# A change to a kernel

A Trainium2 kernel in raw Bass. Each change is traced through the code before it is run; then its result is given, and at the end why.

## The inputs

From the reference program:

~~~python
D_MODEL = 1024
BATCH = 1
SEQ = 512
DEPTH = 2
CHUNK = 64
N_A_LAYERS = DEPTH // 2
N_B_LAYERS = DEPTH - N_A_LAYERS
A_HEADS = 8
A_DQK = D_MODEL // 16
A_DV = D_MODEL // 8
A_QK = A_HEADS * A_DQK
A_V = A_HEADS * A_DV
A_IN = 2 * A_QK + 2 * A_V + 2 * A_HEADS
B_HEADS = 16
B_DH = D_MODEL // B_HEADS
B_DIM = B_HEADS * B_DH
LEFT_CHUNKS = 8
BAND = (LEFT_CHUNKS + 1) * CHUNK
MAX_REL = 256
N_REL = 2 * MAX_REL + 1
D_FF = -(-8 * D_MODEL // (3 * 256)) * 256
EPS = 1e-6
NEG_INIT = -1e30
DEPTH_2 = 1
HEAD_DIM = 64
DA_HEADS = 4
DA_QK = DA_HEADS * 2 * HEAD_DIM
DA_V = DA_HEADS * 2 * HEAD_DIM
NA_HEADS = 8
NA_W = NA_HEADS * HEAD_DIM
GRID_W = 64
NA_ROWS = 8
NA_COLS = 16
Q_BLOCK = 128
D_FF_2 = int(math.ceil(8 * D_MODEL / 3 / 256) * 256)
IN_COLS = 2 * DA_QK + DA_V + 3 * NA_W + 2 * D_MODEL
NEG = -1e30
_drawn_inputs = setup_inputs
def setup_inputs(seed=0):
    out = dict(first_inputs(seed))
    for name, value in second_inputs(seed + 1).items():
        if name != "x":
            out[name + "_2"] = value
    return out
def setup_inputs(seed=0):
    import zlib
    import numpy as np
    out = dict(_drawn_inputs(seed))
    spreads = {}
    factors = {'b_rel_bias': 3.807,
     'kv_norm_g': 3.245,
     'lambda_q1_2': 8.0,
     'subln_w_2': 3.631,
     'rpb_2': 4.007,
     'post_mix_w_2': 3.373,
     'pre_ffn_w_2': 3.435,
     'post_ffn_w_2': 4.84}
    for name, (base, spread) in spreads.items():
        noise = np.random.default_rng([zlib.crc32(name.encode()), seed]).standard_normal(out[name].shape)
        drawn = base * np.exp(spread * noise) if base else spread * noise
        out[name] = __import__('jax').numpy.asarray(drawn.astype(out[name].dtype))
    for name, factor in factors.items():
        out[name] = (out[name] * factor).astype(out[name].dtype)
    return out
~~~

## The kernel

This version passes the check below. Parts that the changes do not touch are left out, as marked.

~~~python
import math
from contextlib import ExitStack
import concourse.bass as bass
from concourse import mybir
F32 = mybir.dt.float32
F32R = mybir.dt.float32r
ACT = mybir.ActivationFunctionType
ALU = mybir.AluOpType
P = 128
S = 512
D = 1024
DT = D // P
TT = S // P
EPS = 1e-6
CHUNK = 64
A_HEADS, A_DQK, A_DV = 8, 64, 128
# ... lines 17 to 27 left out
UP = 1.0 / SCALE
# ... lines 29 to 34 stand in the diff
class Stage:
    def __init__(self, kind, blocks, kt=DT):
        self.kind, self.blocks, self.kt = kind, blocks, kt
        self.elems = {"merge": None, "down": kt * P}.get(kind, SLOT)
def plan():
    st = {}
    def add(name, kind, blocks, kt=DT, squares=False):
        st[name] = Stage(kind, blocks, kt)
        st[name].squares = squares
# ... lines 44 to 60 left out
        for half, kt in enumerate(HALVES):
# ... lines 62 to 67 left out
        x.b0, x.h0, x.r0, x.m0, x.s0 = b, h, r, m, s
# ... lines 69 to 97 left out
def build(nc, x, a_w_in, a_b_gate, a_g_head, a_w_out, b_w_q, b_rel_bias, b_w_o, kv_norm_g, w_kv,
# ... lines 99 to 101 left out
    st = plan()
    att = attentions()
    with ExitStack() as ctx:
        def sem(name):
            return ctx.enter_context(nc.semaphore(name))
        def sb(name, shape, dt=F32):
# ... lines 108 to 120 stand in the diff
        wh = sb("wh", [P, 2, SLOT], F32R)
        wl = sb("wl", [P, 2, SLOT], F32R)
        res = sb("res", [P, DT, S])
        xh = sb("xh", [P, DT, S], F32R)
        xl = sb("xl", [P, DT, S], F32R)
# ... lines 126 to 128 left out
        def at(name, kb, shape, dt=F32):
            return nc.alloc_sbuf_tensor_at(name, shape, dt, offset=region_base + int(kb * KB))
        work = at("work", 64, [P, 4, S])
# ... lines 132 to 137 stand in the diff
        rpsrc = at("rpsrc", 54, [NA_HEADS * 15, 31])
# ... lines 139 to 141 left out
        qk = at("qk", 0, [P, DT, S])
        va = at("va", 16, [P, TT, D])
        og = at("og", 32, [P, DT, S])
        pt = at("pt", 48, [P, 2, 4, S])
        wg = at("wg", 73, [P, DT, 16])
        wgh = at("wgh", 74, [P, DT, 16], F32R)
        wgl = at("wgl", 75, [P, DT, 16], F32R)
        gi = at("gi", 76, [16, S])
# ... lines 150 to 163 left out
        brow = at("brow", 102.25, [16, 1])
        bk = at("bk", 0, [P, DT, S])
        bv = at("bv", 16, [P, TT, D])
        bq = at("bq", 32, [P, DT, S])
        relt = at("relt", 72, [P, B_HEADS, S])
        cva = at("cva", 16, [P, TT, 512])
        qkb = at("qkb", 24, [P, DT, S])
        cvb = at("cvb", 40, [P, TT, 512])
# ... lines 172 to 180 left out
        psum = ctx.enter_context(nc.psum_tensor("psum", [P, 8, S], F32))
        ext_dram = nc.dram_tensor("ext_scratch", [B_HEADS, EXT], F32, kind="Internal").ap()
        rp_dram = nc.dram_tensor("rp_scratch", [NA_HEADS * 15, RPW], F32, kind="Internal").ap()
        w_loaded = [sem("w_loaded0"), sem("w_loaded1")]
# ... lines 185 to 196 stand in the diff
        rpt_in, rpt_ready = [sem("rpt_in0"), sem("rpt_in1")], sem("rpt_ready")
        const = sem("const")
        gain_t, gain_out, gain_ready = sem("gain_t"), sem("gain_out"), sem("gain_ready")
        xt_done, xt_out = sem("xt_done"), sem("xt_out")
        wg_hi, wg_lo, g_done, g_step, g_act = sem("wg_hi"), sem("wg_lo"), sem("g_done"), sem("g_step"), sem("g_act")
# ... lines 202 to 204 left out
        a_den, a_abs, a_step, a_sq, a_ss, a_ln, a_rs, a_gated, a_hi, a_lo = (
            sem(n) for n in ("a_den", "a_abs", "a_step", "a_sq", "a_ss", "a_ln", "a_rs", "a_gated", "a_hi", "a_lo"))
        s_done, s_biased, s_exp, s_inv, s_prob = (sem(n) for n in ("s_done", "s_biased", "s_exp", "s_inv", "s_prob"))
        t_done, t_out, pv_done, y_hi, y_lo = (sem(n) for n in ("t_done", "t_out", "pv_done", "y_hi", "y_lo"))
# ... lines 209 to 225 stand in the diff
        def _(sp):
            def sources(name, i):
                s = st[name]
# ... lines 229 to 311 left out
            sp.dma_start(rp_dram, rppad[:, :]).then_inc(tab_out, 16)
            sp.wait_ge(tab_out, 32)
            load(st["A_qk"], "A_qk", 1, 0)
# ... lines 315 to 322 stand in the diff
            for t in range(TT):
                sp.wait_ge(ot_out, 2 * (t + 1))
# ... lines 325 to 327 left out
        def _(pool):
# ... lines 329 to 358 left out
            pool.wait_ge(a_mask, A_HEADS * TT)
# ... lines 360 to 365 stand in the diff
                pool.wait_ge(rpt_in[h % 2], 32 * (h // 2 + 1))
# ... lines 367 to 371 left out
        def _(act):
            def split(pair, b, par, n):
                act.wait_ge(w_loaded[par], (pair + 1) * 32)
# ... lines 375 to 424 stand in the diff
                    if s.kind == "merge":
# ... lines 426 to 433 stand in the diff
                finish(last, 1)
# ... lines 435 to 456 stand in the diff
                    if t < r.units:
# ... lines 458 to 482 left out
                    if which == "DA" and 0 <= u < r.units and u % TT == TT - 1:
                        act.wait_ge(d_ss, u // TT + 1)
                        nc.scalar.activation(datmp[:, 0, :], psum[:, 2 + (r.y0 + u // TT) % 2, :], ACT.Ln,
                                             bias=eps[:, 1:2]).then_inc(d_ln, 1)
                        act.wait_ge(d_ln, u // TT + 1)
                        nc.scalar.activation(datmp[:, 0, :], datmp[:, 0, :], ACT.Exp, scale=-0.5).then_inc(d_rs, 1)
# ... lines 489 to 495 stand in the diff
            nc.scalar.activation(lam[0:1, 2:4], lam[0:1, 0:2], ACT.Exp).then_inc(lam_exp, 1)
            for t in range(DT):
# ... lines 498 to 503 stand in the diff
            split(0, 0, 0, SLOT)
# ... lines 505 to 522 stand in the diff
            for h in range(A_HEADS + 2):
                if h < A_HEADS:
                    act.wait_ge(a_mrow, h + 1)
# ... lines 526 to 540 left out
                if 1 <= h <= A_HEADS:
# ... lines 542 to 544 left out
                    if h >= 2:
# ... lines 546 to 571 stand in the diff
            softmax("NA", ybh)
# ... lines 573 to 584 stand in the diff
        @block.vector
        def _(dve):
# ... lines 587 to 591 left out
            def add_square(event, t, buf):
                dve.wait_ge(tile_sq, t + 8 * event + 1)
                dve.wait_ge(ss_zero, event + 1)
# ... lines 595 to 626 stand in the diff
                    if f == 2 and half == 0:
                        vec.tensor_copy(r, ps[:, 0:1, :]).then_inc(block_out, 1)
# ... lines 629 to 640 stand in the diff
                dve.wait_ge(block_out, b + 1)
                vec.tensor_tensor(work[:, 2, :], work[:, 0, :], work[:, 1, :], ALU.add).then_inc(m_sum, 1)
# ... lines 643 to 652 stand in the diff
                    if s.kind == "merge":
# ... lines 654 to 661 stand in the diff
                finish(last, 1)
            def norm_scale(k):
                dve.wait_ge(norm_root, k + 1)
# ... lines 665 to 684 stand in the diff
                    if t < r.units:
# ... lines 686 to 756 left out
            vec.tensor_scalar(gains[:, 0:GHEAD], gains[:, 0:GHEAD], math.sqrt(D), None, ALU.mult).then_inc(gain_ready, 1)
            vec.tensor_scalar(gains[:, GHEAD:BGATE2], gains[:, GHEAD:BGATE2], math.sqrt(A_DV), None,
# ... lines 759 to 764 stand in the diff
                vec.tensor_tensor_reduce(lrow[0:1, 2 * i, :], lrow[0:1, 2 * i, :], lrow[0:1, 2 * i + 1, :], 1.0, 0.0,
                                         ALU.mult, ALU.add, lam[0:1, i:i + 1]).then_inc(lam_step, 1)
# ... lines 767 to 769 left out
            vec.tensor_scalar(lam[0:1, 4:5], lam[0:1, 4:5], -LAMBDA_INIT, None, ALU.add).then_inc(lam_step, 1)
# ... lines 771 to 803 stand in the diff
# ... lines 804 to 827 left out
                if h >= 2:
                    e = h - 2
# ... lines 830 to 860 stand in the diff
                                     op0=ALU.mult, op1=ALU.min).then_inc(absd_scaled, 1)
            softmax("DA", yah, yal)
# ... lines 863 to 888 stand in the diff
            def three(out, a_hi, a_lo, b_hi, b_lo, start, stop):
                mm(out, a_hi, b_lo, start=start, stop=False)
                mm(out, a_lo, b_hi, start=False, stop=False)
                return mm(out, a_hi, b_hi, start=False, stop=stop)
# ... lines 893 to 903 left out
            def multiply(name, b, par, first):
                s = st[name]
                pe.wait_ge(w_lo, b + 1)
                if not isinstance(b, int) or b >= 2:
# ... lines 908 to 913 stand in the diff
# ... lines 914 to 944 left out
            def merge(b, par):
# ... lines 946 to 948 left out
                for a in range(2):
                    inh, inl = (xh, xl) if par == 0 else ((yah, yal), (ybh, ybl))[a]
                    for k in range(kt):
                        c = (a * kt + k) * P
# ... lines 953 to 959 stand in the diff
                    with nc.tensor.Fori(0, s.blocks // 2) as j:
                        merge(s.b0 + 2 * j, 0)
# ... lines 962 to 967 stand in the diff
                    multiply(name, s.b0 + 3, 1, False)
                elif s.blocks > 4:
                    with nc.tensor.Fori(1, s.blocks // 2) as j:
                        multiply(name, s.b0 + 2 * j, 0, False)
# ... lines 972 to 982 stand in the diff
# ... lines 983 to 1027 left out
            for k in range(DT):
                if k >= 2:
                    pe.wait_ge(xt_out, k - 1)
                for t in range(TT):
# ... lines 1032 to 1052 stand in the diff
            for h in range(A_HEADS + 2):
                if h < A_HEADS:
# ... lines 1055 to 1070 left out
                if 1 <= h <= A_HEADS:
# ... lines 1072 to 1078 left out
                    for t in range(TT):
                        last = mm(psum[:, 2 + e % 2, t * P:S], ones[:, :], pt[:, e % 2, t, 0:S - t * P],
# ... lines 1081 to 1102 stand in the diff
                    lambda h, k: cva[:, k, h * P:(h + 1) * P])
            softmax("NA", lambda h, m: half(qkb, h), lambda h, m: half(qkb, h, 4),
# ... lines 1105 to 1115 stand in the diff
                    pe.wait_ge(ot_out, i - 1)
# ... lines 1117 to 1139 left out
~~~

## The check

Each version is built for the chip and then run in the instruction-level simulator with its race detector on. The run must end, and the outputs must be finite and agree with the reference within bounds. A version can fail by a data race, a semaphore race, a deadlock, NaN or inf, wrong values, a read of memory that it has not written, or a refusal by the build. The simulator fills memory that was never written with NaN and refuses most reads of bytes that still belong to an earlier tile.

## Change 1, to the kernel above

~~~diff
--- before.py
+++ after.py
@@ -29,6 +29,7 @@
 SLOT = 8 * 256
 (MIX0, FFN0, KVN, MIX1, FFN1, FINAL, PREMIX, POSTMIX, PREFFN, POSTFFN) = (8 * i for i in range(10))
 GHEAD, BGATE2, SUBLN, NGAIN = 80, 88, 104, 105
+FINPRE = NGAIN
 EXT = 640
 RPW = 127
 NRO = 14
@@ -108,13 +109,14 @@
             return ctx.enter_context(nc.sbuf_tensor(name, shape, dt))
         ident = sb("ident", [P, P])
         ones = sb("ones", [P, P])
-        gains = sb("gains", [P, NGAIN])
+        gains = sb("gains", [P, NGAIN + DT])
         ss = sb("ss", [P, S])
         rs = sb("rs", [P, S])
         rowmax = sb("rowmax", [P, P])
         rowsum = sb("rowsum", [P, P])
         rowinv = sb("rowinv", [P, P])
         lam = sb("lam", [P, 8])
+        rst = sb("rst", [P, TT, 8])
         namask = sb("namask", [P, GRID_W])
         eps = sb("eps", [P, 2])
         stage = sb("stage", [P, 2, SLOT])
@@ -132,6 +134,9 @@
         hidh = at("hidh", 0, [P, 12, S], F32R)
         hidl = at("hidl", 24, [P, 12, S], F32R)
         acc = at("acc", 48, [P, DT, S])
+        ss2 = at("ss2", 48, [P, S])
+        x2h = at("x2h", 72, [P, DT, S], F32R)
+        x2l = at("x2l", 88, [P, DT, S], F32R)
         xin = at("xin", 0, [P, TT, D])
         extsrc = at("extsrc", 48, [B_HEADS, N_REL])
         ext = at("ext", 51, [B_HEADS, EXT])
@@ -185,12 +190,14 @@
         w_hi, w_lo = sem("w_hi"), sem("w_lo")
         mm_done = sem("mm_done")
         block_out = sem("block_out")
-        n_full, n_hi, n_lo = sem("n_full"), sem("n_hi"), sem("n_lo")
+        n_hi, n_lo = sem("n_hi"), sem("n_lo")
         norm_sum = sem("norm_sum")
         norm_root, norm_rs, ss_zero = sem("norm_root"), sem("norm_rs"), sem("ss_zero")
         sq_src, tile_sq, ss_added = sem("sq_src"), sem("tile_sq"), sem("ss_added")
-        h_sig, h_act, h_hi, h_lo = sem("h_sig"), sem("h_act"), sem("h_hi"), sem("h_lo")
-        m_a, m_sum, m_hi, m_lo = sem("m_a"), sem("m_sum"), sem("m_hi"), sem("m_lo")
+        tile_sq2, ss2_added, fin_step, fin_root = sem("tile_sq2"), sem("ss2_added"), sem("fin_step"), sem("fin_root")
+        rst_t, rst_ready, h_in, o_out = sem("rst_t"), sem("rst_ready"), sem("h_in"), sem("o_out")
+        h_sig, h_act, h_full, h_hi, h_lo = sem("h_sig"), sem("h_act"), sem("h_full"), sem("h_hi"), sem("h_lo")
+        m_sig, m_a, m_sum, m_hi, m_lo = sem("m_sig"), sem("m_a"), sem("m_sum"), sem("m_hi"), sem("m_lo")
         x_in, small_in, gate_in = sem("x_in"), sem("small_in"), sem("gate_in")
         tab_in, tab_step, tab_out = sem("tab_in"), sem("tab_step"), sem("tab_out")
         relt_in, relt_ready = sem("relt_in"), sem("relt_ready")
@@ -209,17 +216,19 @@
         d_sq, d_ss, d_ln, d_rs, d_full, absd_ready, absd_scaled = (
             sem(n) for n in ("d_sq", "d_ss", "d_ln", "d_rs", "d_full", "absd_ready", "absd_scaled"))
         post_scaled, ot_done, ot_out, stored = sem("post_scaled"), sem("ot_done"), sem("ot_out"), sem("stored")
-        EVENT = {"x": 0, "A_out": 1, "down01": 2, "B_out": 3, "down11": 4, "final": 5, "C_out": 6,
-                 "post_mix": 7, "down21": 8}
+        EVENT = {"x": 0, "A_out": 1, "down01": 2, "B_out": 3, "down11": 4, "C_out": 5, "post_mix": 6, "down21": 7}
+        SPLIT = {"x": (0, xh, xl, MIX0), "A_out": (1, x2h, x2l, FFN0), "down01": (2, xh, xl, KVN),
+                 "mix1": (3, xh, xl, MIX1), "B_out": (4, x2h, x2l, FFN1), "down11": (5, xh, xl, FINPRE),
+                 "post_mix": (6, xh, xl, PREFFN)}
         block = ctx.enter_context(nc.Block())
-        def run_pairs(eng, stage_, step):
+        def run_pairs(eng, stage_, step, start):
             n = stage_.blocks // 2 - 1
-            if n > 1 and stage_.b0:
-                with eng.Fori(0, n) as j:
+            if n - start > 1:
+                with eng.Fori(start, n) as j:
                     step(j, 0)
                     step(j, 1)
             else:
-                for j in range(n):
+                for j in range(start, n):
                     step(j, 0)
                     step(j, 1)
         @block.sync
@@ -315,8 +324,8 @@
             load(st["A_qk"], "A_qk", 1, 1)
             for name in list(st)[1:]:
                 load_stage(name)
-                if name == "A_out":
-                    sp.wait_ge(a_lo, A_HEADS)
+                if name == "down01":
+                    sp.wait_ge(mm_done, st["down01"].b0)
                     src = bass.AP(ext_dram.tensor, 0, [[1, P], [EXT, B_HEADS], [1, S]])
                     sp.dma_start(relt[:, :, :], src).then_inc(relt_in, 16)
             out_t = out[0].rearrange("(t p) d -> p t d", p=P)
@@ -360,6 +369,7 @@
             nc.gpsimd.memset(relt[0:CHUNK, :, 0:CHUNK], UP * NEG).then_inc(relt_ready, 1)
             pool.wait_ge(relt_ready, 1)
             pool.wait_ge(s_biased, att["DA"].s0)
+            pool.wait_ge(mm_done, st["down11"].b0)
             nc.gpsimd.iota(absd[:, :], pattern=[[2, 896]], base=-768, channel_multiplier=-2,
                            allow_small_or_imprecise_dtypes=True).then_inc(absd_ready, 1)
             for h in range(NA_HEADS):
@@ -375,50 +385,57 @@
                 if not isinstance(b, int) or b >= 2:
                     act.wait_ge(mm_done, b - 1)
                 nc.scalar.copy(wh[:, par, 0:n], stage[:, par, 0:n]).then_inc(w_hi, 1)
-            def squares(name, b, i, par):
+            def part_hi(which, t, src):
+                n, hi, lo, gain = SPLIT[which]
+                nc.scalar.activation(hi[:, bass.ds(t, 1), :], src, ACT.Identity,
+                                     scale=gains[:, bass.ds(t + gain, 1)]).then_inc(n_hi, 1)
+            def outputs(name, b, i, par):
                 two = st[name].kind != "down"
                 act.wait_ge(block_out, b + 1)
                 for a in range(2 if two else 1):
                     t = 2 * i + a if two else i
-                    src = acc if name in ("C_out", "down21") else res
+                    buf = 2 * par + a if two else par
+                    tile = (acc if name in ("C_out", "down21") else res)[:, bass.ds(t, 1), :]
                     act.wait_ge(ss_added, t + 8 * EVENT[name] - (3 if two else 1))
-                    nc.scalar.activation(work[:, (2 * par + a if two else par):(2 * par + a if two else par) + 1, :],
-                                         src[:, bass.ds(t, 1), :], ACT.Square).then_inc(tile_sq, 1)
+                    if name == "down11" and (not isinstance(t, int) or t >= 2):
+                        act.wait_ge(ss2_added, t - 1)
+                    if name in SPLIT:
+                        part_hi(name, t, tile)
+                    nc.scalar.activation(work[:, buf:buf + 1, :], tile, ACT.Square).then_inc(tile_sq, 1)
+                    if name == "down11":
+                        nc.scalar.activation(work[:, 2 + par:3 + par, :], tile, ACT.Square,
+                                             scale=gains[:, bass.ds(t + FINAL, 1)]).then_inc(tile_sq2, 1)
             def epilogue(name, b, i, par):
                 s = st[name]
-                ps = psum[:, 2 * par:2 * par + 2, :]
-                act.wait_ge(mm_done, b + 1)
-                if s.kind == "tokens":
-                    dst = {"A_v": va, "B_v": bv, "C_va": cva, "C_vb": cvb}[name]
-                    nc.scalar.copy(dst[:, :, bass.ds(i * 256, 256)],
-                                   ps.rearrange("p a (t n) -> p (a t) n", n=256)).then_inc(block_out, 1)
-                elif s.kind == "copy":
-                    dst = {"A_qk": qk, "B_k": bk, "B_q": bq, "C_qka": qk, "C_qkb": qkb}[name]
-                    nc.scalar.copy(dst[:, bass.ds(i * 2, 2), :], ps).then_inc(block_out, 1)
-                elif s.kind == "sigmoid":
-                    nc.scalar.activation(og[:, bass.ds(i * 2, 2), :], ps, ACT.Sigmoid).then_inc(block_out, 1)
+                if s.kind == "sigmoid":
+                    act.wait_ge(block_out, b + 1)
+                    nc.scalar.activation(og[:, bass.ds(i * 2, 2), :], work[:, 2 * par:2 * par + 2, :],
+                                         ACT.Sigmoid).then_inc(o_out, 1)
                 elif s.kind == "up":
-                    nc.scalar.activation(work[:, 0, :], ps[:, 0, :], ACT.Sigmoid).then_inc(h_sig, 1)
+                    t = s.h0 + i
+                    act.wait_ge(h_in, t + 1)
+                    nc.scalar.activation(work[:, 1, :], work[:, 0, :], ACT.Sigmoid).then_inc(h_sig, 1)
+                    act.wait_ge(h_full, t + 1)
+                    nc.scalar.copy(hidh[:, bass.ds(i, 1), :], work[:, 2 + par:3 + par, :]).then_inc(h_hi, 1)
+                elif s.squares:
+                    outputs(name, b, i, par)
+            def merge_epilogue(s, b, j, par):
+                if par == 0:
                     act.wait_ge(block_out, b + 1)
-                    nc.scalar.copy(hidh[:, bass.ds(i, 1), :], work[:, 2 + par:3 + par, :]).then_inc(h_hi, 1)
-                elif s.kind in ("residual", "store", "down"):
-                    if s.squares:
-                        squares(name, b, i, par)
-            def merge_epilogue(s, b, j, par):
-                act.wait_ge(mm_done, b + 1)
-                if par == 0:
-                    nc.scalar.activation(work[:, 0, :], psum[:, 0, :], ACT.Sigmoid,
-                                         bias=gains[:, bass.ds(j + BGATE2, 1)])
-                    nc.scalar.activation(work[:, 1, :], psum[:, 1, :], ACT.Sigmoid,
-                                         bias=gains[:, bass.ds(j + BGATE2 + DT, 1)]).then_inc(block_out, 1)
+                    nc.scalar.activation(work[:, 0, :], work[:, 0, :], ACT.Sigmoid,
+                                         bias=gains[:, bass.ds(j + BGATE2, 1)]).then_inc(m_sig, 1)
+                    nc.scalar.activation(work[:, 1, :], work[:, 1, :], ACT.Sigmoid,
+                                         bias=gains[:, bass.ds(j + BGATE2 + DT, 1)]).then_inc(m_sig, 1)
                 else:
                     act.wait_ge(m_sum, s.m0 + j + 1)
                     nc.scalar.copy(mgh[:, bass.ds(j, 1), :], work[:, 2:3, :]).then_inc(m_hi, 1)
-            def linear(name):
+            def linear(name, norm=None):
                 s = st[name]
                 def step(j, par):
                     b = s.b0 + 2 * j + par
                     split(s.b0 // 2 + j + par, b + 1, 1 - par, weights_of(s, 1 - par))
+                    if norm and isinstance(j, int) and j == par == 0:
+                        norm()
                     finish(j, par)
                 def finish(j, par):
                     b = s.b0 + 2 * j + par
@@ -426,8 +443,11 @@
                         merge_epilogue(s, b, j, par)
                     else:
                         epilogue(name, b, 2 * j + par, par)
-                run_pairs(nc.scalar, s, step)
                 last = s.blocks // 2 - 1
+                if last:
+                    step(0, 0)
+                    step(0, 1)
+                run_pairs(nc.scalar, s, step, 1)
                 step(last, 0)
                 if s.next:
                     split(s.next.b0 // 2, s.next.b0, 0, weights_of(s.next, 0))
@@ -435,22 +455,17 @@
             def root(k):
                 act.wait_ge(norm_sum, k + 1)
                 nc.scalar.activation(rs[:, :], psum[:, 4, :], ACT.Sqrt, bias=eps[:, 0:1]).then_inc(norm_root, 1)
-            def norm_split(n, used):
-                if used:
-                    act.wait_ge(mm_done, used)
-                for t in range(DT):
-                    act.wait_ge(n_full, DT * n + t + 1)
-                    nc.scalar.copy(xh[:, t, :], work[:, t % 4, :]).then_inc(n_hi, 1)
             def feed_forward(f):
-                nc.scalar.preload_act_table(ACT.Sigmoid)
-                for half in range(2):
-                    linear(f"up{f}{half}")
-                    linear(f"down{f}{half}")
-            def plain_squares(name, src):
-                for t in range(DT):
-                    act.wait_ge(sq_src, DT * {"final": 0, "post_mix": 1}[name] + t + 1)
-                    act.wait_ge(ss_added, 8 * EVENT[name] + t - 3)
-                    nc.scalar.activation(work[:, t % 4, :], src[:, t, :], ACT.Square).then_inc(tile_sq, 1)
+                def norm():
+                    root((1, 3, 6)[f])
+                    nc.scalar.preload_act_table(ACT.Sigmoid)
+                linear(f"up{f}0", norm)
+                linear(f"down{f}0")
+                linear(f"up{f}1")
+                linear(f"down{f}1")
+            def rows_of_rs(n):
+                act.wait_ge(rst_t, n + 1)
+                nc.scalar.copy(rst[:, :, :], psum[:, 6, 0:TT * 8].rearrange("p (t h) -> p t h", t=TT)).then_inc(rst_ready, 1)
             def softmax(which, yh):
                 r = att[which]
                 for t in range(r.units + r.lag + 4):
@@ -489,7 +504,7 @@
                         act.wait_ge(d_full, u // TT + 1)
                         nc.scalar.copy(yh[:, u // TT, :], datmp[:, 1, :]).then_inc(y_hi, 1)
             act.wait_ge(gain_t, 1)
-            nc.scalar.copy(gains[:, :], psum[:, 7, 0:NGAIN]).then_inc(gain_out, 1)
+            nc.scalar.copy(gains[:, 0:NGAIN], psum[:, 7, 0:NGAIN]).then_inc(gain_out, 1)
             act.wait_ge(gate_in, 16)
             nc.scalar.copy(wgh[:, :, :], wg[:, :, :]).then_inc(wg_hi, 1)
             act.wait_ge(lam_step, 2)
@@ -498,6 +513,9 @@
                 act.wait_ge(xt_done, t + 1)
                 nc.scalar.copy(res[:, t, :], psum[:, 4 + t % 2, :]).then_inc(xt_out, 1)
                 act.wait_ge(xt_out, t + 1)
+                if t == 0:
+                    act.wait_ge(gain_ready, 3)
+                part_hi("x", t, res[:, t:t + 1, :])
                 if t >= 4:
                     act.wait_ge(ss_added, t - 3)
                 nc.scalar.activation(work[:, t % 4, :], res[:, t, :], ACT.Square).then_inc(tile_sq, 1)
@@ -505,18 +523,18 @@
             act.wait_ge(const, 6)
             root(0)
             nc.scalar.preload_act_table_set(LN_EXP)
-            norm_split(0, 0)
-            act.wait_ge(g_step, 1)
+            act.wait_ge(g_step, 2)
             act.dma_start(gf[:, :], gi[A_HEADS:2 * A_HEADS, :]).then_inc(gf_in, 16)
-            act.wait_ge(g_step, 2)
+            act.wait_ge(g_step, 3)
             nc.scalar.activation(lf[:, :], lf[:, :], ACT.Exp, scale=-1.0).then_inc(g_act, 1)
             act.wait_ge(g_act, 1)
             nc.scalar.activation(lf[:, :], lf[:, :], ACT.Ln, bias=1.0).then_inc(g_act, 1)
             nc.scalar.preload_act_table(ACT.Sigmoid)
             linear("A_qk")
+            rows_of_rs(0)
+            linear("A_v")
             act.wait_ge(u_t, 1)
             nc.scalar.copy(ut[:, :, :], psum[:, 6, 0:TT * A_HEADS].rearrange("p (t h) -> p t h", t=TT)).then_inc(u_ready, 1)
-            linear("A_v")
             linear("A_o")
             act.wait_ge(u_ready, 1)
             nc.scalar.preload_act_table_set(LN_EXP)
@@ -546,26 +564,25 @@
                         act.wait_ge(a_ss, h - 1)
                     nc.scalar.activation(hq[:, :], hs[:, :], ACT.Square).then_inc(a_sq, 1)
             linear("A_out")
-            root(1)
-            norm_split(1, st["A_out"].b0 + 4)
             feed_forward(0)
-            root(2)
-            norm_split(2, st["down01"].b0 + 8)
-            linear("B_k")
+            linear("B_k", lambda: root(2))
+            rows_of_rs(1)
             linear("B_v")
-            norm_split(3, st["B_v"].b0 + 4)
+            act.wait_ge(mm_done, st["B_v"].b0 + 4)
+            for t in range(DT):
+                part_hi("mix1", t, res[:, t:t + 1, :])
             linear("B_q")
             nc.scalar.preload_act_table(ACT.Exp)
             softmax("B", xh)
             linear("B_out")
-            root(3)
-            norm_split(4, st["B_out"].b0 + 4)
             feed_forward(1)
-            root(4)
-            plain_squares("final", res)
-            root(5)
-            norm_split(5, st["down11"].b0 + 8)
-            for name in ("C_qka", "C_va", "C_qkb", "C_vb"):
+            def both_norms():
+                root(4)
+                act.wait_ge(fin_step, 2)
+                nc.scalar.activation(work[:, 0, :], work[:, 0, :], ACT.Sqrt, bias=eps[:, 0:1]).then_inc(fin_root, 1)
+            linear("C_qka", both_norms)
+            rows_of_rs(2)
+            for name in ("C_va", "C_qkb", "C_vb"):
                 linear(name)
             nc.scalar.preload_act_table_set(LN_EXP)
             softmax("DA", yah)
@@ -573,12 +590,15 @@
             nc.scalar.preload_act_table(ACT.Sigmoid)
             linear("C_merge")
             linear("C_out")
-            root(6)
-            plain_squares("post_mix", res)
+            root(5)
+            for t in range(DT):
+                act.wait_ge(sq_src, t + 1)
+                part_hi("post_mix", t, res[:, t:t + 1, :])
+            for t in range(DT):
+                act.wait_ge(ss_added, 8 * EVENT["post_mix"] + t - 3)
+                nc.scalar.activation(work[:, t % 4, :], res[:, t, :], ACT.Square).then_inc(tile_sq, 1)
+            feed_forward(2)
             root(7)
-            norm_split(6, st["C_out"].b0 + 4)
-            feed_forward(2)
-            root(8)
             for t in range(2 * TT):
                 act.wait_ge(ot_done, t + 1)
                 nc.scalar.copy(acc[:, t, :], psum[:, 4 + t % 2, :]).then_inc(ot_out, 1)
@@ -595,32 +615,60 @@
                 if not isinstance(t, int) or 8 * event + t:
                     dve.wait_ge(ss_added, t + 8 * event)
                 vec.tensor_tensor(ss[:, :], ss[:, :], work[:, buf, :], ALU.add).then_inc(ss_added, 1)
+            def part_lo(which, t, src):
+                n, hi, lo, gain = SPLIT[which]
+                dve.wait_ge(n_hi, t + DT * n + 1)
+                vec.scalar_tensor_tensor(out=lo[:, bass.ds(t, 1), :], in0=src, scalar=gains[:, bass.ds(t + gain, 1)],
+                                         in1=hi[:, bass.ds(t, 1), :].bitcast(F32),
+                                         op0=ALU.mult, op1=ALU.subtract).then_inc(n_lo, 1)
+            def outputs(name, i, par, two):
+                for a in range(2 if two else 1):
+                    t = 2 * i + a if two else i
+                    if name in SPLIT:
+                        part_lo(name, t, res[:, bass.ds(t, 1), :])
+                    add_square(EVENT[name], t, 2 * par + a if two else par)
+                    if name == "down11":
+                        dve.wait_ge(tile_sq2, t + 1)
+                        dve.wait_ge(ss2_added, t + 1)
+                        vec.tensor_tensor(ss2[:, :], ss2[:, :], work[:, 2 + par, :], ALU.add).then_inc(ss2_added, 1)
             def epilogue(name, b, i, par):
                 s = st[name]
                 ps = psum[:, 2 * par:2 * par + 2, :]
-                if s.kind == "up":
+                both = rs[:, :].unsqueeze(1).to_broadcast([P, 2, S])
+                dve.wait_ge(mm_done, b + 1)
+                if s.kind == "tokens":
+                    if isinstance(i, int) and i == 0:
+                        dve.wait_ge(rst_ready, {"A_v": 1, "B_v": 2}.get(name, 3))
+                    dst = {"A_v": va, "B_v": bv, "C_va": cva, "C_vb": cvb}[name]
+                    vec.tensor_tensor(dst[:, :, bass.ds(i * 256, 256)], ps.rearrange("p a (t n) -> p (a t) n", n=256),
+                                      rst[:, :, 0:1].to_broadcast([P, TT, 256]), ALU.mult).then_inc(block_out, 1)
+                elif s.kind == "copy":
+                    dst = {"A_qk": qk, "B_k": bk, "B_q": bq, "C_qka": qk, "C_qkb": qkb}[name]
+                    vec.tensor_tensor(dst[:, bass.ds(i * 2, 2), :], ps, both, ALU.mult).then_inc(block_out, 1)
+                elif s.kind == "sigmoid":
+                    if not isinstance(i, int) or i >= 2:
+                        dve.wait_ge(o_out, i - 1)
+                    vec.tensor_tensor(work[:, 2 * par:2 * par + 2, :], ps, both, ALU.mult).then_inc(block_out, 1)
+                elif s.kind == "up":
                     t = s.h0 + i
+                    vec.tensor_tensor(work[:, 0, :], ps[:, 0, :], rs[:, :], ALU.mult).then_inc(h_in, 1)
+                    vec.tensor_tensor(work[:, 2 + par, :], ps[:, 1, :], rs[:, :], ALU.mult).then_inc(block_out, 1)
                     dve.wait_ge(h_sig, t + 1)
-                    vec.tensor_tensor(work[:, 1, :], work[:, 0, :], ps[:, 0, :], ALU.mult).then_inc(h_act, 1)
+                    vec.tensor_tensor(work[:, 0, :], work[:, 0, :], work[:, 1, :], ALU.mult).then_inc(h_act, 1)
                     dve.wait_ge(h_act, t + 1)
-                    vec.tensor_tensor(work[:, 2 + par, :], work[:, 1, :], ps[:, 1, :], ALU.mult).then_inc(block_out, 1)
+                    vec.tensor_tensor(work[:, 2 + par, :], work[:, 0, :], work[:, 2 + par, :], ALU.mult).then_inc(h_full, 1)
                     dve.wait_ge(h_hi, t + 1)
                     vec.tensor_tensor(hidl[:, bass.ds(i, 1), :], work[:, 2 + par:3 + par, :],
                                       hidh[:, bass.ds(i, 1), :].bitcast(F32), ALU.subtract).then_inc(h_lo, 1)
                 elif s.kind == "residual":
-                    dve.wait_ge(mm_done, b + 1)
                     r = res[:, bass.ds(2 * i, 2), :]
                     vec.tensor_tensor(r, r, ps, ALU.add).then_inc(block_out, 1)
-                    for a in range(2):
-                        add_square(EVENT[name], 2 * i + a, 2 * par + a)
+                    outputs(name, i, par, True)
                 elif s.kind == "store":
-                    dve.wait_ge(mm_done, b + 1)
                     vec.tensor_copy(acc[:, bass.ds(2 * i, 2), :], ps).then_inc(block_out, 1)
-                    for a in range(2):
-                        add_square(EVENT[name], 2 * i + a, 2 * par + a)
+                    outputs(name, i, par, True)
                 elif s.kind == "down":
                     f, half = int(name[4]), int(name[5])
-                    dve.wait_ge(mm_done, b + 1)
                     r = (acc if f == 2 else res)[:, bass.ds(i, 1), :]
                     if half == 1:
                         dve.wait_ge(block_out, st[f"down{f}0"].b0 + 8)
@@ -629,12 +677,14 @@
                     else:
                         vec.tensor_tensor(r, r, ps[:, 0:1, :], ALU.add).then_inc(block_out, 1)
                     if half == 1:
-                        add_square(EVENT[name], i, par)
+                        outputs(name, i, par, False)
             def merge_epilogue(s, b, j, par):
+                dve.wait_ge(mm_done, b + 1)
                 if par == 0:
+                    vec.tensor_tensor(work[:, 0:2, :], psum[:, 0:2, :], rs[:, :].unsqueeze(1).to_broadcast([P, 2, S]),
+                                      ALU.mult).then_inc(block_out, 1)
                     return
-                dve.wait_ge(block_out, b)
-                dve.wait_ge(mm_done, b + 1)
+                dve.wait_ge(m_sig, 2 * (s.m0 + j + 1))
                 vec.tensor_tensor(work[:, 0, :], work[:, 0, :], psum[:, 2, :], ALU.mult).then_inc(m_a, 1)
                 vec.tensor_tensor(work[:, 1, :], work[:, 1, :], psum[:, 3, :], ALU.mult).then_inc(block_out, 1)
                 dve.wait_ge(m_a, s.m0 + j + 1)
@@ -643,10 +693,12 @@
                 dve.wait_ge(m_hi, s.m0 + j + 1)
                 vec.tensor_tensor(mgl[:, bass.ds(j, 1), :], work[:, 2:3, :],
                                   mgh[:, bass.ds(j, 1), :].bitcast(F32), ALU.subtract).then_inc(m_lo, 1)
-            def linear(name):
+            def linear(name, norm=None):
                 s = st[name]
                 def step(j, par):
                     split(s.b0 + 2 * j + par + 1, 1 - par, weights_of(s, 1 - par))
+                    if norm and isinstance(j, int) and j == par == 0:
+                        norm()
                     finish(j, par)
                 def finish(j, par):
                     b = s.b0 + 2 * j + par
@@ -654,8 +706,11 @@
                         merge_epilogue(s, b, j, par)
                     else:
                         epilogue(name, b, 2 * j + par, par)
-                run_pairs(vec, s, step)
                 last = s.blocks // 2 - 1
+                if last:
+                    step(0, 0)
+                    step(0, 1)
+                run_pairs(vec, s, step, 1)
                 step(last, 0)
                 if s.next:
                     split(s.next.b0, 0, weights_of(s.next, 0))
@@ -665,20 +720,13 @@
                 vec.reciprocal(rs[:, :], rs[:, :]).then_inc(norm_rs, 1)
                 vec.memset(ss[:, :], 0.0).then_inc(ss_zero, 1)
                 dve.wait_ge(norm_rs, k + 1)
-            def norm(n, gain):
-                for t in range(DT + 1):
-                    if t < DT:
-                        vec.scalar_tensor_tensor(out=work[:, t % 4, :], in0=res[:, t, :],
-                                                 scalar=gains[:, gain + t:gain + t + 1], in1=rs[:, :],
-                                                 op0=ALU.mult, op1=ALU.mult).then_inc(n_full, 1)
-                    if t >= 1:
-                        dve.wait_ge(n_hi, DT * n + t)
-                        vec.tensor_tensor(xl[:, t - 1, :], work[:, (t - 1) % 4, :],
-                                          xh[:, t - 1, :].bitcast(F32), ALU.subtract).then_inc(n_lo, 1)
             def feed_forward(f):
-                for half in range(2):
-                    linear(f"up{f}{half}")
-                    linear(f"down{f}{half}")
+                linear(f"up{f}0", lambda: norm_scale((1, 3, 6)[f]))
+                linear(f"down{f}0")
+                linear(f"up{f}1")
+                if f == 1:
+                    vec.memset(ss2[:, :], 0.0).then_inc(ss2_added, 1)
+                linear(f"down{f}1")
             def softmax(which, yh, yl):
                 r = att[which]
                 for t in range(r.units + r.lag + 5):
@@ -759,6 +807,9 @@
                               ALU.mult).then_inc(gain_ready, 1)
             vec.tensor_scalar(gains[:, SUBLN:NGAIN], gains[:, SUBLN:NGAIN], (1.0 - LAMBDA_INIT) * math.sqrt(2 * DH),
                               None, ALU.mult).then_inc(gain_ready, 1)
+            dve.wait_ge(gain_ready, 3)
+            vec.tensor_tensor(gains[:, FINPRE:FINPRE + DT], gains[:, FINAL:FINAL + DT], gains[:, PREMIX:PREMIX + DT],
+                              ALU.mult).then_inc(gain_ready, 1)
             dve.wait_ge(wg_hi, 1)
             vec.tensor_tensor(wgl[:, :, :], wg[:, :, :], wgh[:, :, :].bitcast(F32), ALU.subtract).then_inc(wg_lo, 1)
             for i in range(2):
@@ -771,33 +822,34 @@
             dve.wait_ge(lam_mm, 1)
             vec.tensor_copy(lam[:, 5:6], psum[:, 7, 256:257]).then_inc(lam_step, 1)
             for t in range(DT):
+                part_lo("x", t, res[:, t:t + 1, :])
                 add_square(0, t, t % 4)
             split(0, 0, SLOT)
             norm_scale(0)
-            dve.wait_ge(gain_ready, 3)
-            norm(0, MIX0)
             dve.wait_ge(g_done, 1)
-            vec.tensor_scalar(gi[:, :], psum[0:16, 5, :], brow[:, 0:1], None, ALU.add).then_inc(g_step, 1)
+            vec.tensor_tensor(gi[:, :], psum[0:16, 5, :], rs[0:16, :], ALU.mult).then_inc(g_step, 1)
+            dve.wait_ge(g_step, 1)
+            vec.tensor_scalar(gi[:, :], gi[:, :], brow[:, 0:1], None, ALU.add).then_inc(g_step, 1)
             dve.wait_ge(gf_in, 16)
             vec.scalar_tensor_tensor(out=lf[:, :], in0=gf[:, :], scalar=-1.0, in1=gf[:, :],
                                      op0=ALU.mult, op1=ALU.max).then_inc(g_step, 1)
             vec.tensor_scalar(gf[:, :], gf[:, :], 0.0, None, ALU.min).then_inc(g_step, 1)
             dve.wait_ge(g_act, 2)
-            dve.wait_ge(g_step, 3)
+            dve.wait_ge(g_step, 4)
             vec.tensor_tensor(lf[:, :], gf[:, :], lf[:, :], ALU.subtract).then_inc(g_step, 1)
-            dve.wait_ge(g_step, 4)
+            dve.wait_ge(g_step, 5)
             vec.tensor_tensor_scan(gb[:, :], ones[0:A_HEADS, 0:1].to_broadcast([A_HEADS, S]), lf[:, :], 0.0,
                                    ALU.mult, ALU.add).then_inc(g_step, 1)
-            dve.wait_ge(g_step, 5)
+            dve.wait_ge(g_step, 6)
             vec.tensor_tensor(gu[:, :], gi[0:A_HEADS, :], gb[:, :], ALU.subtract).then_inc(g_step, 1)
-            dve.wait_ge(g_step, 6)
+            dve.wait_ge(g_step, 7)
             vec.tensor_tensor_scan(gm[:, :], gu[:, :], gu[:, :], NEG, ALU.max, ALU.max).then_inc(g_step, 1)
-            dve.wait_ge(g_step, 7)
+            dve.wait_ge(g_step, 8)
             vec.scalar_tensor_tensor(out=gn[:, :], in0=gb[:, :], scalar=-1.0, in1=gm[:, :],
                                      op0=ALU.mult, op1=ALU.subtract).then_inc(g_step, 1)
             for name in ("A_qk", "A_v", "A_o"):
                 linear(name)
-            dve.wait_ge(block_out, st["A_o"].b0 + 4)
+            dve.wait_ge(o_out, 4)
             for h in range(A_HEADS + 2):
                 if h < A_HEADS:
                     for t in range(TT):
@@ -830,31 +882,32 @@
                     dve.wait_ge(a_hi, e + 1)
                     vec.tensor_tensor(xl[:, e, :], og[:, e, :], xh[:, e, :].bitcast(F32), ALU.subtract).then_inc(a_lo, 1)
             linear("A_out")
-            norm_scale(1)
-            norm(1, FFN0)
             feed_forward(0)
-            norm_scale(2)
-            norm(2, KVN)
-            linear("B_k")
+            linear("B_k", lambda: norm_scale(2))
             linear("B_v")
-            norm(3, MIX1)
+            for t in range(DT):
+                part_lo("mix1", t, res[:, t:t + 1, :])
             linear("B_q")
             dve.wait_ge(relt_ready, 1)
             softmax("B", xh, xl)
             linear("B_out")
-            norm_scale(3)
-            norm(4, FFN1)
             feed_forward(1)
-            norm_scale(4)
-            for t in range(DT + 1):
-                if t < DT:
+            def both_norms():
+                norm_scale(4)
+                w = work[:, 0, :]
+                vec.tensor_tensor(w, psum[:, 5, :], rs[:, :], ALU.mult).then_inc(fin_step, 1)
+                dve.wait_ge(fin_step, 1)
+                vec.tensor_tensor(w, w, rs[:, :], ALU.mult).then_inc(fin_step, 1)
+                for t in range(DT):
                     vec.scalar_tensor_tensor(out=res[:, t, :], in0=res[:, t, :], scalar=gains[:, FINAL + t:FINAL + t + 1],
-                                             in1=rs[:, :], op0=ALU.mult, op1=ALU.mult).then_inc(sq_src, 1)
-                if t >= 1:
-                    add_square(5, t - 1, (t - 1) % 4)
-            norm_scale(5)
-            norm(5, PREMIX)
-            for name in ("C_qka", "C_va", "C_qkb", "C_vb"):
+                                             in1=rs[:, :], op0=ALU.mult, op1=ALU.mult).then_inc(fin_step, 1)
+                dve.wait_ge(fin_root, 1)
+                vec.reciprocal(w, w).then_inc(fin_step, 1)
+                dve.wait_ge(fin_step, DT + 3)
+                vec.tensor_tensor(rs[:, :], rs[:, :], w, ALU.mult).then_inc(fin_step, 1)
+                dve.wait_ge(fin_step, DT + 4)
+            linear("C_qka", both_norms)
+            for name in ("C_va", "C_qkb", "C_vb"):
                 linear(name)
             dve.wait_ge(absd_ready, 1)
             vec.scalar_tensor_tensor(out=absd[:, :], in0=absd[:, :], scalar=-1.0, in1=absd[:, :],
@@ -863,26 +916,24 @@
             softmax("NA", ybh, ybl)
             linear("C_merge")
             linear("C_out")
-            norm_scale(6)
+            def add_scaled(gain, before):
+                for t in range(DT + 1):
+                    if t < DT:
+                        vec.scalar_tensor_tensor(out=acc[:, t, :], in0=acc[:, t, :], scalar=gains[:, gain + t:gain + t + 1],
+                                                 in1=rs[:, :], op0=ALU.mult, op1=ALU.mult).then_inc(post_scaled, 1)
+                    if t >= 1:
+                        dve.wait_ge(post_scaled, before + t)
+                        vec.tensor_tensor(res[:, t - 1, :], res[:, t - 1, :], acc[:, t - 1, :], ALU.add).then_inc(sq_src, 1)
+                    if t >= 2 and gain == POSTMIX:
+                        part_lo("post_mix", t - 2, res[:, t - 2:t - 1, :])
+            norm_scale(5)
+            add_scaled(POSTMIX, 0)
+            part_lo("post_mix", DT - 1, res[:, DT - 1:DT, :])
             for t in range(DT):
-                vec.scalar_tensor_tensor(out=acc[:, t, :], in0=acc[:, t, :], scalar=gains[:, POSTMIX + t:POSTMIX + t + 1],
-                                         in1=rs[:, :], op0=ALU.mult, op1=ALU.mult).then_inc(post_scaled, 1)
-            for t in range(DT + 1):
-                if t < DT:
-                    dve.wait_ge(post_scaled, t + 1)
-                    vec.tensor_tensor(res[:, t, :], res[:, t, :], acc[:, t, :], ALU.add).then_inc(sq_src, 1)
-                if t >= 1:
-                    add_square(7, t - 1, (t - 1) % 4)
+                add_square(6, t, t % 4)
+            feed_forward(2)
             norm_scale(7)
-            norm(6, PREFFN)
-            feed_forward(2)
-            norm_scale(8)
-            for t in range(DT):
-                vec.scalar_tensor_tensor(out=acc[:, t, :], in0=acc[:, t, :], scalar=gains[:, POSTFFN + t:POSTFFN + t + 1],
-                                         in1=rs[:, :], op0=ALU.mult, op1=ALU.mult).then_inc(post_scaled, 1)
-            for t in range(DT):
-                dve.wait_ge(post_scaled, DT + t + 1)
-                vec.tensor_tensor(res[:, t, :], res[:, t, :], acc[:, t, :], ALU.add).then_inc(sq_src, 1)
+            add_scaled(POSTFFN, DT)
         @block.tensor
         def _(pe):
             mm = nc.tensor.matmul
@@ -908,6 +959,8 @@
                     pe.wait_ge(block_out, b - 1)
                 sem_, count = ready(name)
                 inh, inl = {"down": (hidh, hidl), "store": (mgh, mgl)}.get(s.kind, (xh, xl))
+                if name[:3] in ("up0", "up1"):
+                    inh, inl = x2h, x2l
                 kt = s.kt
                 whp, wlp = wh[:, par], wl[:, par]
                 if s.kind == "tokens":
@@ -953,7 +1006,7 @@
                         last = three(psum[:, 2 * par + a, :], wh[:, par, c:c + P], wl[:, par, c:c + P],
                                      inh[:, k, :], inl[:, k, :], k == 0, k == kt - 1)
                 last.then_inc(mm_done, 1)
-            def linear(name):
+            def linear(name, norm=None):
                 s = st[name]
                 if s.kind == "merge":
                     pe.wait_ge(y_lo, att["NA"].y0 + 4)
@@ -962,6 +1015,8 @@
                         merge(s.b0 + 2 * j + 1, 1)
                     return
                 multiply(name, s.b0, 0, True)
+                if norm is not None:
+                    norm_total(norm)
                 multiply(name, s.b0 + 1, 1, False)
                 if s.blocks == 4:
                     multiply(name, s.b0 + 2, 0, False)
@@ -972,11 +1027,23 @@
                         multiply(name, s.b0 + 2 * j + 1, 1, False)
             def norm_total(k):
                 pe.wait_ge(ss_added, 8 * (k + 1))
+                if k == 4:
+                    pe.wait_ge(ss2_added, DT + 1)
+                    mm(psum[:, 5, :], ones[:, :], ss2[:, :], start=True, stop=True)
                 mm(psum[:, 4, :], ones[:, :], ss[:, :], start=True, stop=True).then_inc(norm_sum, 1)
             def feed_forward(f):
-                for half in range(2):
-                    linear(f"up{f}{half}")
-                    linear(f"down{f}{half}")
+                linear(f"up{f}0", (1, 3, 6)[f])
+                linear(f"down{f}0")
+                linear(f"up{f}1")
+                linear(f"down{f}1")
+            def turn_rs(n):
+                if n == 2:
+                    pe.wait_ge(fin_step, DT + 4)
+                else:
+                    pe.wait_ge(norm_rs, (1, 3)[n])
+                for t in range(TT):
+                    last = nc.tensor.transpose(psum[:, 6, t * 8:(t + 1) * 8], rs[0:8, t * P:(t + 1) * P], ident[0:8, 0:8])
+                last.then_inc(rst_t, 1)
             def softmax(which, q_of, k_of, v_of):
                 r = att[which]
                 for t in range(r.units + r.lag + 4):
@@ -1032,21 +1099,21 @@
                     last = nc.tensor.transpose(psum[:, 4 + k % 2, t * P:(t + 1) * P], xin[:, t, k * P:(k + 1) * P],
                                                ident[:, :])
                 last.then_inc(xt_done, 1)
-            pe.wait_ge(xt_out, DT)
-            norm_total(0)
             pe.wait_ge(wg_lo, 1)
             for k in range(DT):
                 pe.wait_ge(n_lo, k + 1)
                 last = three(psum[0:16, 5, :], wgh[:, k, :], wgl[:, k, :], xh[:, k, :], xl[:, k, :],
                              k == 0, k == DT - 1)
             last.then_inc(g_done, 1)
+            norm_total(0)
             linear("A_qk")
-            pe.wait_ge(g_step, 8)
+            turn_rs(0)
+            linear("A_v")
+            pe.wait_ge(g_step, 9)
             for t in range(TT):
                 last = nc.tensor.transpose(psum[:, 6, t * A_HEADS:(t + 1) * A_HEADS], gu[:, t * P:(t + 1) * P],
                                            ident[0:A_HEADS, 0:A_HEADS])
             last.then_inc(u_t, 1)
-            linear("A_v")
             linear("A_o")
             pe.wait_ge(block_out, st["A_o"].b0 + 4)
             pe.wait_ge(u_ready, 1)
@@ -1081,22 +1148,21 @@
                                   start=(t == 0), stop=(t == TT - 1))
                     last.then_inc(a_den, 1)
             linear("A_out")
-            norm_total(1)
             feed_forward(0)
-            norm_total(2)
-            for name in ("B_k", "B_v", "B_q"):
-                linear(name)
+            linear("B_k", 2)
+            turn_rs(1)
+            linear("B_v")
+            linear("B_q")
             pe.wait_ge(block_out, st["B_q"].b0 + 4)
             def half(tensor, h, tile0=0):
                 return tensor[DH * (h % 2):DH * (h % 2) + DH, tile0 + h // 2, :]
             softmax("B", lambda h, m: half(bq, h), lambda h, m: half(bk, h),
                     lambda h, k: bv[:, k, h * DH:(h + 1) * DH])
             linear("B_out")
-            norm_total(3)
             feed_forward(1)
-            norm_total(4)
-            norm_total(5)
-            for name in ("C_qka", "C_va", "C_qkb", "C_vb"):
+            linear("C_qka", 4)
+            turn_rs(2)
+            for name in ("C_va", "C_qkb", "C_vb"):
                 linear(name)
             pe.wait_ge(block_out, st["C_vb"].b0 + 2)
             softmax("DA", lambda h, m: half(qk, 2 * h + m), lambda h, m: half(qk, 2 * h + m, 4),
@@ -1105,11 +1171,10 @@
                     lambda h, k: cvb[:, k, h * DH:(h + 1) * DH])
             linear("C_merge")
             linear("C_out")
-            norm_total(6)
+            norm_total(5)
+            feed_forward(2)
             norm_total(7)
-            feed_forward(2)
-            norm_total(8)
-            pe.wait_ge(sq_src, 3 * DT)
+            pe.wait_ge(sq_src, 2 * DT)
             for i in range(2 * TT):
                 t, a = divmod(i, 2)
                 if i >= 2:
~~~

### Trace

1. Hunks in order.
 - Constants: `FINPRE = NGAIN` (105), `gains` 8 columns wider, new `rst` [128,4,8], `ss2` at 48 KiB, `x2h` at 72, `x2l` at 88.
 - Semaphores: `n_full` goes. `tile_sq2`, `ss2_added`, `fin_step`, `fin_root`, `rst_t`, `rst_ready`, `h_in`, `o_out`, `h_full`, `m_sig` arrive. `EVENT` is renumbered; `SPLIT` is new; `run_pairs` takes a start.
 - Sync: the `relt` load moves to after `down01`, behind `mm_done`. Pool: `absd` waits on `mm_done` of `down11`.
 - ACT: `part_hi`, `outputs`, new epilogues, `norm` inside `linear`, `rows_of_rs` on bank 6.
 - DVE: `part_lo`, epilogues that multiply by `rs` or `rst`, the `both_norms` chain, `g_step` one longer.
 - PE: `x2h`/`x2l` for up0 and up1, `norm_total` after a stage's first block, `turn_rs` into bank 6, the gate product moved ahead of `norm_total(0)`, and `pe.wait_ge(xt_out, DT)` removed.

2. Space: `rst` adds 128 bytes per partition and `gains` 32. `x2l` ends at 88+16 = 104 KiB, exactly where `relt` (72 + 32) ends, so the region need not grow. Small growth.

3. Do `x2h`/`x2l` collide with `relt`? The load waits `mm_done >= st["down01"].b0`, which means every block up to `up01` has finished, and those are the readers of `x2h`. The next writes to `x2h` come in `B_out`, behind `block_out` from DVE, which comes after softmax B in the printed order. For up1, `absd` waits on `mm_done` of `down11`. These overlaps are ordered by the printed waits.

4. Norm counts. `norm_total(k)` waits `8*(k+1)`, and events x, A_out, down01, B_out, down11, C_out, post_mix, down21 are 0 to 7, with feed-forward using 1, 3, 6. They match. `ss2_added`: the memset gives 1, eight adds give 9 = DT+1, matching PE's wait. `fin_step`: two products give 2, eight scalings give 10, the reciprocal 11 = DT+3, the last product 12 = DT+4. Both waits fit.

5. `up` epilogue, t = 0: DVE writes `work[:,0]` (`h_in`), then `work[:,2]` (`block_out`). ACT writes `work[:,1]` after `h_in`. DVE multiplies after `h_sig`, then after `h_act`, and increments `h_full`; ACT copies to `hidh`; DVE subtracts after `h_hi`. At t = 1 the write to `work[:,0]` follows DVE's own reads and the waited sigmoid. At t = 2 `work[:,2]` is rewritten after `h_hi >= 1` was waited. Could PE overwrite banks 0 and 1 early? `block_out` is attached to the second PSUM read, which comes after the first on the same engine. That is ordered, since vector instructions run in the strict FIFO the Trainium skill's PSUM page describes.

6. Does the norm inside `linear` deadlock? PE runs `multiply(b0)`, then `norm_total`. ACT splits block b0+1 with `mm_done >= b0`, then runs `root`. DVE splits, then runs `norm_scale`. The sums come from the previous stage's last finish or, for `up20`, from the `post_mix` loops, earlier on DVE and ACT. No cycle appears.

7. `g_step` after the extra multiply: gi 1, bias 2, lf 3, gf 4, difference 5, scan 6, gu 7, gm 8, gn 9. ACT waits 2 and 3, DVE 4 to 8, PE 9. The printed counts agree; hidden waits on `g_step` cannot be judged.

8. `turn_rs(0)` waits `norm_rs >= 1`, and DVE's `A_v` epilogue waits `rst_ready >= 1`. The later write of `gu` into bank 6 follows `linear("A_v")`, whose third block needs `block_out` from an epilogue behind `rst_ready`. Bank 6 is therefore read before it is rewritten.

9. The opening of PE. The input transposes write `psum[:, 4 + k % 2, ...]`, with only `if k >= 2: pe.wait_ge(xt_out, k - 1)`. For k = 7 the wait is `xt_out >= 6`: ACT has copied tiles 0 to 5. Tile 7 goes into bank 5, and `last.then_inc(xt_done, 1)` brings `xt_done` to 8. Formerly `pe.wait_ge(xt_out, DT)` followed, so tiles 6 and 7 were copied out before anything else was written to bank 5. Now the next lines are `pe.wait_ge(wg_lo, 1)`, then for k = 0 `pe.wait_ge(n_lo, 1)`, then `three(psum[0:16, 5, :], ...)`, which writes bank 5, partitions 0 to 15, with start=True.

10. Does `n_lo >= 1` imply `xt_out >= 8`? `n_lo` 1 comes from `part_lo("x", 0, ...)`, which waits `n_hi >= 1`. `n_hi` 1 is ACT's `part_hi("x", 0, ...)` in its iteration t = 0, after `xt_out` 1. ACT then still has to run the square of tile 0 and iterations 1 to 7. So `n_lo >= 1` carries only `xt_out >= 1`.

11. Does `wg_lo` carry it? It is DVE's subtraction after `wg_hi`, which ACT increments before its x loop. No.

12. Could a later wait come before the write? The k = 7 gate product waits `n_lo >= 8`, which does imply tile 7's copy, but the k = 0 product has already written bank 5 by then. `norm_total(0)` waits `ss_added >= 8`, but it now stands after the gate product and targets bank 4.

13. The timing. When PE finishes transposing tile 7, ACT may still be on tile 6: copy, `part_hi`, square. Only then does it run `nc.scalar.copy(res[:, 7, :], psum[:, 5, :])`. PE can issue the k = 0 product at once. The PE write and the ACT read meet in bank 5, quadrant 0, with nothing ordering them. The Trainium skill's PSUM page says TensorE writing and ScalarE reading one bank and quadrant at once raises a collision, without arbitration. Tile 7's first 16 partitions could also be lost.

14. Elsewhere: `FINPRE` columns are written by DVE before any use in down11, and ACT's gains copy covers only 0:NGAIN. `sq_src` reaches 16 = 2*DT as waited. `post_scaled` runs 0 to 16 through `before`. These close.

15. Weighing: the removed `xt_out` wait leaves the first gate product unordered against the copy of tile 7 on every schedule, and it occurs at the start of the run. The expected end is a data race on PSUM bank 5, ahead of any wrong value in an output.

Verdict before the run: it fails with a data race (chance of passing: 4 in 100).

### Result

The version failed with a data race.

~~~text
PsumBankConflict: PSUM bank conflict (core 0): Activation READ(psum) and the earlier PE WRITE(psum) both use PSUM bank 5, partitions 0-31, and nothing orders them: the earlier instruction is PE instruction #39 and engine Activation is only synchronized with PE instructions through #34.
Prior Instruction I-6352 :  PE Matmult out=[dt.float32@psum_set+2560:[[4096, 16], [1, 512]]] in=[dt.float32r@xh_set+512:[[4096, 128], [1, 512]], dt.float32r@wgl_69_set+16:[[128, 128], [1, 16]]] start_tensor_calc=False stop_tensor_calc=False tile_size=(128, 32) tile_position=(0, 0) 
Current Instruction I-1209 : ACT TensorCopy wait:S[xt_done]>=8 out=[dt.float32@res_set+3584:[[4096, 128], [1, 512]]] in=[dt.float32@psum_set+2560:[[4096, 128], [1, 512]]]  update:S[xt_out]++1
~~~

## Trying a fix

Steps 9 to 13 found this fault. PE #39 is the k = 0 gate product writing bank 5; Activation's I-1209 reads tile 7 there, synchronized only through PE #34. The repair makes PE wait for eight `xt_out` increments before that write. Bank 4's later write is already covered.

~~~diff
--- before.py
+++ after.py
@@ -1100,4 +1100,5 @@
                                                ident[:, :])
                 last.then_inc(xt_done, 1)
+            pe.wait_ge(xt_out, DT)
             pe.wait_ge(wg_lo, 1)
             for k in range(DT):
~~~

All eight transposes precede the restored wait, and ACT's eight copies need only those transposes and DVE's earlier gain and sum steps, so no cycle arises. The copy of tile 7 then precedes the gate product. No space or count changes. The remaining risk is a later fault that this early one hid, such as an unprinted table load into the 72 to 104 KiB region now used by `x2h` and `x2l`; the printed waits look complete. Chance of passing: 77 in 100.

The patched version failed with a data race.

~~~text
RaceCondition: Single-core race (core 0)
WRITE(work_49) without proper synchronization with prior op READ(work_49) which is Activation instruction #50, but this WRITE is only synchronized with Activation instructions through #49.
Prior Instruction I-1273 : ACT Activation wait:S[block_out]>=12 out=[dt.float32@og_65_set+3072:[[4096, 128], [1, 1024]]] in=[dt.float32@work_49_set+1024:[[2048, 128], [1, 1024]], 0, 1, 0] func=ActivationFunctionType.Sigmoid  update:S[o_out]++1
Current Instruction I-1280 : ACT Activation out=[dt.float32@work_49_set+1024:[[2048, 128], [1, 256]]] in=[dt.float32@psum_set+3328:[[4096, 128], [1, 256]], dt.float32@ut_78_set+16:[[32, 128], [1, 1]], -1, 0] func=ActivationFunctionType.Exp  update:S[a_d]++1
~~~

### A second try, on top of the first

The run bears out the first repair: the bank 5 conflict is gone, and a fault it hid shows. READ #50 (I-1273) is ACT's last `A_o` sigmoid, reading `work[:, 2:4, :]` behind `block_out` >= 12. I-1280 is ACT's exponential in the A attention, overwriting the start of `work[:, 2, :]`. The sigmoid used to read PSUM; change 1 made its source `work`. Its `o_out` increment is awaited only by DVE, with `dve.wait_ge(o_out, 4)`. PE enters the attention on `block_out`, which comes before that sigmoid finishes, and `act.wait_ge(u_ready, 1)` covers an older copy. ACT therefore needs completion of all four sigmoids before its attention writes. One wait after `linear("A_o")` supplies it; no other printed reuse of `work` lacks a chain.

~~~diff
--- before.py
+++ after.py
@@ -537,4 +537,5 @@
             nc.scalar.copy(ut[:, :, :], psum[:, 6, 0:TT * A_HEADS].rearrange("p (t h) -> p t h", t=TT)).then_inc(u_ready, 1)
             linear("A_o")
+            act.wait_ge(o_out, 4)
             act.wait_ge(u_ready, 1)
             nc.scalar.preload_act_table_set(LN_EXP)
~~~

`A_o` has four blocks, each sigmoid adds one to `o_out`, and all four are issued by ACT before the new wait, so it can be met and closes the reuse for every tile of `work`. Later stages chain through `h_sig`, `h_hi`, `m_sig` and `ss_added`. The risk left is in the unrun remainder: reuse of the 72 to 104 KiB region and loads on unprinted lines. Chance of passing: 73 in 100.

The patched version passed the check.

The run confirms that the two waits together pass; it was not run on a chip. The first patched run tested the `xt_out` wait alone, and no run tested the `o_out` wait alone. Together they cure both faults that the check reported, giving up overlap of the gate product with later tile copies. Whether a chip would meet the second, a write after the same engine's own read, was not tested. The first try's "PE #39 is the k = 0 gate product" is false: the message's operands `xh_set+512` and `wgl_69_set+16` are those of k = 1. Its "the printed waits look complete" was wrong too, since none ordered ACT's attention write after the last `A_o` sigmoid. The exponential that makes this write stands on left-out lines, so the second try rests on the message for it. "Need only" is false: the copies also follow `act.wait_ge(gate_in, 16)`. "Awaited only by DVE, with" is incomplete: `dve.wait_ge(o_out, i - 1)` waits too.

## Why change 1 failed

The deciding rule, from the message and the Trainium skill's PSUM page, is that two engines may not touch one bank and quadrant unordered. Before the change `pe.wait_ge(xt_out, DT)` protected bank 5, and `n_lo` also came after `norm_scale(0)`, which needs all eight squares. By that page, where the two accesses meet in time a chip raises `PSUM_COLLISION` and the read mostly returns wrong data; this was not run on a chip.

The second fault's rule comes from its message: an engine's own place in program order did not, for the check, order a write to `work` after that engine's unfinished read. Before the change the `A_o` sigmoid read PSUM, so `work` had no such reader there.

The trace in hindsight. The forecast was right, by the real cause of the first failure. Steps 9 to 13 decided it. The message names the k = 1 matmul where the trace followed k = 0; the same gap covers both, since `n_lo` 2 proves only `xt_out` 2.

A false count stands in step 7: it lists "DVE 4 to 8", but DVE also waits `dve.wait_ge(g_step, 1)`, so its waits are 1 and 4 to 8; nothing follows from it.

Step 3 rests partly on unprinted lines: the address of `absd` and the readers of `relt` in softmax B. The first result does not test steps 3 to 8, because the run stopped at the opening; the patched version keeps those parts and passed. No step asked whether ACT, after `linear("A_o")`, must wait for its own sigmoids, which now read `work`. The run after the first try showed that the check requires it.

To carry over. When a change starts a consumer earlier by waiting per tile, check that the per-tile count also covers every pending read of the PSUM bank that the consumer writes, above all where a wait for the whole set was removed. When a change gives an instruction a new source buffer, check that the next write to that buffer is ordered after the read by a wait, a chain of waits or an explicit drain; for the two instructions here this check asked for that even on the same engine.
